# A change to a kernel

A Trainium2 kernel in raw Bass. Each change is traced through the code before it is run; then its result is given, and at the end why.

## The inputs

From the reference program:

~~~python
D_MODEL = 1024
BATCH = 1
SEQ = 1024
DEPTH = 1
GRID_W = 64
HEAD_DIM = 64
NA_HEADS = 4
NA_ROWS_MAX = 8
NA_COLS = 16
SWA_Q_HEADS = 8
SWA_KV_HEADS = 2
SWA_WINDOW = 128
SWA_BLOCK = 128
POOL_WINDOWS = (2, 4, 8, 16)
POOL_GROUP_DIM = 64
D_A = NA_HEADS * HEAD_DIM
D_B = SWA_Q_HEADS * HEAD_DIM
D_BKV = SWA_KV_HEADS * HEAD_DIM
D_C = len(POOL_WINDOWS) * POOL_GROUP_DIM
D_MIX = D_A + D_B + D_C
D_IN = 3 * D_A + D_B + 2 * D_BKV + D_C
N_GROUPS = 4
EXPERTS_PER_GROUP = 8
N_EXPERTS = N_GROUPS * EXPERTS_PER_GROUP
TOP_K_INNER = 2
D_EXPERT = 256
RMS_EPS = 1e-6
kernel_name = 'hybrid_natten_swa_pool_hmoe_encoder'
_drawn_inputs = setup_inputs
def setup_inputs(seed: int = 0) -> dict:
    key = jax.random.key(seed)
    ks = jax.random.split(key, 17)
    n = jax.random.normal
    f32 = jnp.float32
    return {
        'x': n(ks[0], (BATCH, SEQ, D_MODEL), f32),
        'norm1_g': 1.0 + 0.05 * n(ks[1], (DEPTH, D_MODEL), f32),
        'w_in': n(ks[2], (DEPTH, D_MODEL, D_IN), f32) * D_MODEL ** -0.5,
        'nat_bias': 0.2 * n(ks[3], (DEPTH, NA_HEADS, 2 * NA_ROWS_MAX - 1, 2 * NA_COLS - 1), f32),
        'swa_sink': n(ks[4], (DEPTH, SWA_Q_HEADS), f32),
        'pool_w': n(ks[5], (DEPTH, len(POOL_WINDOWS), POOL_GROUP_DIM, POOL_GROUP_DIM), f32) * POOL_GROUP_DIM ** -0.5,
        'pool_scale': 1.0 + 0.1 * n(ks[6], (DEPTH, D_C), f32),
        'w_out': n(ks[7], (DEPTH, D_MIX, D_MODEL), f32) * D_MIX ** -0.5,
        'norm2_g': 1.0 + 0.05 * n(ks[8], (DEPTH, D_MODEL), f32),
        'router_g_w': n(ks[9], (DEPTH, D_MODEL, N_GROUPS), f32) * D_MODEL ** -0.5,
        'router_g_b': 0.01 * n(ks[10], (DEPTH, N_GROUPS), f32),
        'router_e_w': n(ks[11], (DEPTH, D_MODEL, N_EXPERTS), f32) * D_MODEL ** -0.5,
        'router_e_b': 0.01 * n(ks[12], (DEPTH, N_EXPERTS), f32),
        'expert_w_gate': n(ks[13], (DEPTH, N_EXPERTS, D_MODEL, D_EXPERT), f32) * D_MODEL ** -0.5,
        'expert_w_up': n(ks[14], (DEPTH, N_EXPERTS, D_MODEL, D_EXPERT), f32) * D_MODEL ** -0.5,
        'expert_w_down': n(ks[15], (DEPTH, N_EXPERTS, D_EXPERT, D_MODEL), f32) * D_EXPERT ** -0.5,
        'final_g': 1.0 + 0.05 * n(ks[16], (D_MODEL,), f32),
    }
def setup_inputs(seed=0):
    import zlib
    import numpy as np
    out = dict(_drawn_inputs(seed))
    spreads = {}
    factors = {'swa_sink': 2.83, 'router_g_b': 3.567, 'router_e_b': 5.039}
    for name, (base, spread) in spreads.items():
        noise = np.random.default_rng([zlib.crc32(name.encode()), seed]).standard_normal(out[name].shape)
        drawn = base * np.exp(spread * noise) if base else spread * noise
        out[name] = __import__('jax').numpy.asarray(drawn.astype(out[name].dtype))
    for name, factor in factors.items():
        out[name] = (out[name] * factor).astype(out[name].dtype)
    return out
~~~

## The kernel

This version passes the check below. Parts that the changes do not touch are left out, as marked.

~~~python
from contextlib import ExitStack
import numpy as np
import concourse.bass as bass
from concourse import mybir
ALU = mybir.AluOpType
ACT = mybir.ActivationFunctionType
F32 = mybir.dt.float32
F32R = mybir.dt.float32r
I32 = mybir.dt.int32
U32 = mybir.dt.uint32
AX_X = mybir.AxisListType.X
P = 128
D = 1024
S = 1024
TT = S // P
KT = D // P
HD = 64
GRID_W = 64
ROWS = S // GRID_W
BW = GRID_W // TT
NA_HEADS, NA_ROWS, NA_COLS = 4, 8, 16
SWA_HEADS, SWA_KV, WINDOW = 8, 2, 128
POOL_WINDOWS = (2, 4, 8, 16)
PAD = 8
D_IN = 3 * NA_HEADS * HD + SWA_HEADS * HD + 2 * SWA_KV * HD + len(POOL_WINDOWS) * HD
MT = D_IN // P
# ... lines 27 to 29 left out
BIG = 1e30
CAP = 80
COLS = 80
N_OVF = (2 * S) // (CAP + 1)
# ... lines 34 to 36 left out
FILL_FIRST = (3, 4, 2, 2)
NOWHERE = 4096
LANES = 16
# ... lines 40 to 51 stand in the diff
POOL_OPS = 16
PE_TILES = (1, 2, 4, 6)
SUM_TILES = (0, 3, 5, 7)
# ... lines 55 to 59 left out
ORDER = [4, 0, 5, 1, 11, 12, 13, 2, 3, 10, 6, 7, 8, 9]
V_TILES = [4, 5, 11]
PROJ = [(0, 0), (1, 0), (0, 1), (1, 1)] + [(i, n) for i in range(2, 14) for n in range(2)]
# ... lines 63 to 75 left out
    for s, (kind, i, g, k0, nk) in enumerate(steps):
# ... lines 77 to 86 left out
        for j, it in enumerate(items):
            ticks[4 * s + 3 + lag + (4 * j) // len(items)].append(it)
    return steps, ticks
def encoder(nc, x, norm1_g, w_in, nat_tab, swa_sink, pool_w, pool_scale, w_out, norm2_g,
# ... lines 91 to 93 left out
    NU = 4 * len(steps)
    h2_d = nc.dram_tensor("h2_rows", [S, D], F32).ap()
    y_d = nc.dram_tensor("expert_rows", [2 * S, D], F32).ap()
    with ExitStack() as ctx:
        KB = 1024
# ... lines 99 to 101 left out
        def at(name, shape, dt, off):
            return nc.alloc_sbuf_tensor_at(name, shape, dt, offset=base + int(off))
        def sem(name):
            return ctx.enter_context(nc.semaphore(name))
# ... lines 106 to 109 left out
        GBC = o
# ... lines 111 to 117 left out
        mneg = at("mneg", [P, NU], F32, o); o += 4 * NU
# ... lines 119 to 125 left out
        iedge = at("iedge", [P, 2, 2 * PAD + 2], F32, o); o += 160
        dvals = at("dvals", [P, 2, 2 * TT], F32, o); o += 128
        g2T = at("g2T", [P, KT], F32, o); o += 32
# ... lines 129 to 134 stand in the diff
        xin = [at(f"xin{i}", [P, D], F32, TD + 4096 * i) for i in range(TT)]
        sqjunk = [at(f"sqjunk{i}", [P, D], F32, TMP + 4096 * i) for i in range(2)]
        rdiag = [at(f"rdiag{t}", [P, P], F32, CU + 32 + 512 * t) for t in range(TT)]
        rbc = at("rbc", [P, S], F32, GBC)
        hThi = at("hThi", [P, KT, S], F32R, H)
        hTlo = at("hTlo", [P, KT, S], F32R, H + 32 * KB)
        wraw = [at(f"wraw{i}", [P, KT, P], F32, W + 4096 * i) for i in range(2)]
        whi = [at(f"whi{i}", [P, KT, P], F32R, W + 8192 + 4096 * i) for i in range(2)]
        wlo = [at(f"wlo{i}", [P, KT, P], F32R, W + 16384 + 4096 * i) for i in range(2)]
        qa = at("qa", [P, 2, S], F32, Q)
        ka = at("ka", [P, 2, S], F32, Q + 8 * KB)
        kb = at("kb", [P, 2, S], F32, Q + 32 * KB)
        vtok = at("vtok", [P, TT, 3 * P], F32, V)
        cu = at("cu", [P, 2, S + 2 * PAD], F32, CU)
        g1rows = at("g1rows", [KT, P], F32, V)
        vT = [at(f"vT{i}", [P, S], F32, TMP + 4096 * i) for i in range(2)]
        te = at("te", [P, NA_HEADS, 3 * P], F32, TD)
# ... lines 152 to 159 stand in the diff
                for i, off in enumerate((H + 32 * KB + 18432, TD + 8 * KB, H + 32 * KB, H + 32 * KB + 9216))]
# ... lines 161 to 168 stand in the diff
        oThi = [at(f"oThi{t}", [P, KT, P], F32R, oslot[t]) for t in range(TT)]
# ... lines 170 to 176 stand in the diff
        hot = at("hot", [P, 2, 2, TG, N_EXP], F32, V)
        rt2 = at("rt2", [P, TT, N_EXP], F32, V + 2048)
        prod = at("prod", [P, 2, 2, TG * N_EXP], F32, V + 3072)
        rs = at("rs", [P, 24, 32], F32, V + 5120)
        row_hot = [at(f"row_hot{i}", [P, 2 * TG, CAP], F32, (H + 56 * KB, W + 49 * KB)[i]) for i in range(2)]
        tile_hot = [at(f"tile_hot{i}", [P, 2 * TG, 2, N_EXP], F32, (H + 61 * KB, W + 53 * KB)[i]) for i in range(2)]
        eoff = [H + 32 * KB, W + 24 * KB, W, H]
# ... lines 184 to 215 left out
        gdiag = [at(f"gdiag{i}", [P, P], F32, W + 32 * KB + 512 * i) for i in range(len(PE_TILES))]
        ps = ctx.enter_context(nc.psum_tensor("ps", [P, 8, 512], F32))
# ... lines 218 to 221 left out
        sq_done = sem("sq_done")
        small_done = sem("small_done")
# ... lines 224 to 230 stand in the diff
        w_in_s = [sem(f"w_in{i}") for i in range(2)]
        w_scaled = sem("w_scaled")
# ... lines 233 to 235 left out
        proj_out = sem("proj_out")
        vtr_done = sem("vtr_done")
        v_ready = sem("v_ready")
        zeroed = sem("zeroed")
        tab_in = sem("tab_in")
        pc_in = sem("pc_in")
# ... lines 242 to 250 stand in the diff
        recip_done = sem("recip_done")
        norm_p = sem("norm_p")
# ... lines 253 to 258 left out
        pool_step = sem("pool_step")
# ... lines 260 to 265 left out
        wolo_done = [sem(f"wolo_done{n}") for n in range(2)]
# ... lines 267 to 341 left out
        NA_STEPS = TT
# ... lines 343 to 350 left out
        def vbank(oi):
            return 6 + oi % 2 if oi < NA_STEPS else 6
        def chunk_ready(eng, n):
            if n >= 0:
                mine = by_vector(n)
# ... lines 356 to 363 stand in the diff
            return c if c < 4 else 4 + c % 4
        def pbuf(u):
            s = u // 4
            if s < NA_STEPS:
                return pna[s % 3][:, u % 4, 0:steps[s][4]]
            return pswa[s % 4][:, u % 4, 1:1 + steps[s][4]]
        def sbank(u):
            return u % 4
        def by_block(tokens):
            return tokens.rearrange("p (b r c) -> p r b c", b=TT, r=ROWS, c=BW)
        def half_rows(bank):
            return bank.rearrange("p (r b c) -> p r b c", r=ROWS // 2, b=TT, c=BW)
# ... lines 376 to 392 left out
        def evacuate_chunk(eng, copy, done, s, c):
            n = chunk_no[(s, c)]
            kind, i, g, k0, nk = steps[s]
            w = min(P, nk - c * P)
            eng.wait_ge(tr_done, n + 1)
            if kind == "na":
                if s >= 2:
                    eng.wait_ge(pv_done, vnum[(s - 2, last_chunk[s - 2])] + 1)
                copy(ptna[s % 2][0:w, c, :], ps[0:w, tbank(n), :]).then_inc(done, 1)
            else:
                before = NA_STEPS - 2 + i if i < 2 else NA_STEPS + 2 * (i - 2) + 1
                eng.wait_ge(pv_done, vnum[(before, last_chunk[before])] + 1)
                copy(ptswa[i % 2][c][:, g, :], ps[:, tbank(n), :]).then_inc(done, 1)
        @block.sync
        def _(sp):
# ... lines 408 to 439 left out
            sp.dma_start(te[:], nat_tab).then_inc(tab_in, 16)
            sp.dma_start(namask[:], c_namask).then_inc(tab_in, 16)
# ... lines 442 to 448 stand in the diff
                if c >= 8:
                    sp.wait_ge(wolo_done[(c - 4) // KT], (c - 4) % KT + 1)
                cols = slice(n * 512, (n + 1) * 512)
                dst = woraw[wo_buf(c)]
                if 2 <= k < 6:
                    for g in range(2):
                        r0 = 256 + (4 * g + k - 2) * HD
                        sp.dma_start(dst[g * HD:(g + 1) * HD, :], w_out[0, r0:r0 + HD, cols]).then_inc(wo_in[wo_count(c)], 16)
                else:
                    sp.dma_start(dst[:], w_out[0, k * P:(k + 1) * P, cols]).then_inc(wo_in[wo_count(c)], 32)
            def load_x1(t):
# ... lines 460 to 477 stand in the diff
            for k in range(4, KT):
                load_wo(1, k)
# ... lines 480 to 575 left out
        def _(pe):
# ... lines 577 to 597 left out
            def project(i, n, ks=range(KT)):
# ... lines 599 to 603 left out
                bank = ps[:, 4 + g % 4, :]
                cols = slice(n * 512, (n + 1) * 512)
# ... lines 606 to 621 left out
            def project_first(half):
                pe.wait_ge(w_split, 2)
                pe.wait_ge(lo_done, 4 * (half + 1))
                cols = slice(256 * half, 256 * half + 256)
# ... lines 626 to 658 left out
            def last_low():
                pe.wait_ge(w_split, 2 * MT)
                for n in range(2):
                    pe.wait_ge(proj_out, 2 * MT - 5 + n)
# ... lines 663 to 672 left out
            def scores(u):
                s, h = u // 4, u % 4
                kind, i, g, k0, nk = steps[s]
                if s < NA_STEPS:
                    if u >= 4:
                        pe.wait_ge(bias_done, u - 3)
                    q = qa[(h % 2) * HD:(h % 2 + 1) * HD, h // 2, i * P:(i + 1) * P]
                    k = ka[(h % 2) * HD:(h % 2 + 1) * HD, h // 2, k0:k0 + nk]
                    mm = nc.tensor.matmul(ps[:, sbank(u), 0:nk], q, k, start=True, stop=True)
# ... lines 682 to 695 stand in the diff
                w = min(P, steps[s][4] - c * P)
                if c == 0:
                    pe.wait_ge(norm_p, sum(not norm_by_vector(u) for u in range(4 * s + 4)))
                    pe.wait_ge(norm_v, sum(norm_by_vector(u) for u in range(4 * s + 4)))
                if n == na_chunks + FIRST_TWO:
                    pe.wait_ge(o_out, NA_STEPS)
# ... lines 702 to 707 left out
            def times_values(s, c):
                kind, i, g, k0, nk = steps[s]
# ... lines 710 to 713 left out
                if c == 0 and oi < 2:
                    pe.wait_ge(proj_out, 2 * MT - 1 + oi)
                if c == 0 and oi >= 2:
                    pe.wait_ge(o_out, oi - 1 if oi <= NA_STEPS else oi)
                bank = ps[:, vbank(oi), :]
# ... lines 719 to 730 left out
            def pooled(i, n):
                pe.wait_ge(pool_step, POOL_OPS)
# ... lines 733 to 736 left out
            pe.wait_ge(proj_out, PROJ.index((ORDER.index(3), 1)) + 1)
# ... lines 738 to 851 left out
            def gate_up(e):
                bank = ps[0:CAP, 2 + e % 2, :].rearrange("q (g f) -> q g f", g=2)
# ... lines 854 to 959 left out
        def _(act):
            act.dma_start(ident[:], c_sq[0]).then_inc(mats_in, 16)
            act.dma_start(g1rows[:], norm1_g[0].rearrange("(k p) -> k p", p=P)).then_inc(tab_in, 16)
            def square(t):
# ... lines 964 to 966 left out
                nc.scalar.activation(sqjunk[t % 2][:], xin[t][:], ACT.Square, scale=D ** -0.5, accum_out=stat[:, 0, t:t + 1]).then_inc(sq_done, 1)
            def high(t):
                for j in range(2):
                    b = 2 * t + j
# ... lines 971 to 1005 stand in the diff
                    act.wait_ge(proj_done, PROJ.index((0, 1)) + 1)
                    act.wait_ge(w_split, 4)
                nc.scalar.copy(whi[0][:], wraw[0][:]).then_inc(w_split, 1)
            def row_scales_copy(n):
                act.wait_ge(r_mm, n + 1)
                nc.scalar.copy(rbc[:, n * 512:(n + 1) * 512], ps[:, 2 + n, :]).then_inc(r_ready, 1)
# ... lines 1012 to 1019 left out
            for t in range(NX, TT):
                square(t)
# ... lines 1022 to 1032 stand in the diff
                buf = pbuf(u)
                if s >= NA_STEPS:
                    buf = pswa[s % 4][:, u % 4, 0:1 + steps[s][4]]
                nc.scalar.activation(buf, buf, ACT.Exp, bias=mneg[:, u:u + 1], scale=-1.0,
                                     accum_out=esum[:, u:u + 1]).then_inc(exp_done, 1)
            def o_evacuate(s):
                kind, i, g, _, _ = steps[s]
                oi = o_steps.index(s)
                act.wait_ge(pv_done, vnum[(s, last_chunk[s])] + 1)
                bank = ps[:, vbank(oi), :]
                if kind == "na":
                    dst = oT[:, 0:2, :].rearrange("p t (r b c) -> p t b r c", r=ROWS, b=TT, c=BW)[:, :, i]
                    src = bank[:, 0:2 * P].rearrange("p (t r c) -> p t r c", t=2, r=ROWS)
                else:
                    dst, src = oT[:, 2:6, i * P:(i + 1) * P], bank.rearrange("p (t q) -> p t q", t=4)
                nc.scalar.copy(dst, src).then_inc(o_out, 1)
            def wo_high(n, k):
                c = n * KT + k
                act.wait_ge(wo_in[wo_count(c)], 32 * max(c // 4, 1))
                nc.scalar.copy(wohi[n][:, k, :], woraw[wo_buf(c)][:]).then_inc(wohi_done[n], 1)
            pending = []
# ... lines 1054 to 1065 stand in the diff
                        for n in range(2):
                            act.wait_ge(pool_mm, 2 * i + n + 1)
                            nc.scalar.mul(oT[:, 6 + i, n * 512:(n + 1) * 512], ps[:, 2 * i + n, :],
# ... lines 1069 to 1087 left out
            def oT_high(t):
                nc.scalar.copy(oThi[t][:], oT[:, :, t * P:(t + 1) * P]).then_inc(oThi_done, 1)
# ... lines 1090 to 1094 left out
            for t in range(1, TT):
                if t == TT - 1:
                    act.wait_ge(wolo_done[0], KT)
                oT_high(t)
            def square2(t):
# ... lines 1100 to 1106 left out
                nc.scalar.activation(junk, x1[:, t, :], ACT.Square, scale=D ** -0.5, accum_out=stat[:, 2, t:t + 1]).then_inc(sq2_done, 1)
# ... lines 1108 to 1192 left out
            nc.scalar.copy(ysb[1][:, 0:512], ps[0:CAP, 6, :]).then_inc(y_out, 1)
            n_ovf = act.value_load(eid[0:1, N_OVF:N_OVF + 1], min_val=0, max_val=N_OVF)
            with act.If(n_ovf > 0):
                with act.Fori(0, N_OVF) as j:
                    with act.If(j < n_ovf):
# ... lines 1198 to 1204 left out
                        nc.scalar.copy(ysb[0][:, 0:512], ps[0:CAP, 4, :]).then_inc(v_ya, 1)
            for t in range(TT):
                if t in PE_TILES:
                    act.wait_ge(c_mm, PE_TILES.index(t) + 1)
                else:
                    act.wait_ge(c_sum, full_sum(t))
                nc.scalar.activation(fo[t][:].rearrange("p (n d) -> p n d", n=2), sum_of(t), ACT.Square, scale=D ** -0.5,
                                     accum_out=stat[:, 0, t:t + 1]).then_inc(c_sq_done, 1)
                act.wait_ge(c_sq_done, t + 1)
                nc.scalar.activation(stat[:, 1, t:t + 1], stat[:, 0, t:t + 1], ACT.Identity, bias=eps_col[:]).then_inc(c_eps, 1)
        @block.vector
        def _(dve):
# ... lines 1217 to 1228 stand in the diff
                                        ALU.mult).then_inc(w_scaled, 1)
            def low(t):
                for j in range(2):
                    b = 2 * t + j
                    dve.wait_ge(hi_done, b + 1)
                    nc.vector.tensor_tensor(hTlo[:, 4 * j:4 * j + 4, t * P:(t + 1) * P],
                                            ps[:, xbank(b), :].rearrange("p (c q) -> p c q", c=4),
                                            hThi[:, 4 * j:4 * j + 4, t * P:(t + 1) * P].bitcast(F32),
                                            ALU.subtract).then_inc(lo_done, 1)
            def values(v):
                for n in range(2):
                    dve.wait_ge(vtr_done, 2 * v + n + 1)
                    nc.vector.tensor_copy(vtok[:, 4 * n:4 * n + 4, v * P:(v + 1) * P],
                                          ps[:, (2 * v + n) % 4, :].rearrange("p (c q) -> p c q", c=4)).then_inc(v_ready, 1)
            def w_low(i):
                dve.wait_ge(w_split, 2 * i + 1)
                nc.vector.tensor_tensor(wlo[i % 2][:], wraw[i % 2][:], whi[i % 2][:].bitcast(F32), ALU.subtract).then_inc(w_split, 1)
# ... lines 1246 to 1251 stand in the diff
            dve.wait_ge(w_scaled, 1)
            w_scale(0)
# ... lines 1254 to 1264 left out
            low(6)
            low(7)
# ... lines 1267 to 1313 stand in the diff
            dve.wait_ge(te_ready, 1)
            dve.wait_ge(sink_set, 1)
            def bias_and_max(u):
                s, h = u // 4, u % 4
                kind, i, g, k0, nk = steps[s]
                dve.wait_ge(score_done, u + 1)
                if kind == "na":
                    if h == 0 and s >= 3:
                        dve.wait_ge(tr_done, chunk_no[(s - 3, last_chunk[s - 3])] + 1)
# ... lines 1323 to 1329 stand in the diff
                        before = s - 4 if s >= NA_STEPS + 4 else (5, 5, 6, 7)[s - NA_STEPS]
                        dve.wait_ge(tr_done, chunk_no[(before, last_chunk[before])] + 1)
                        nc.vector.tensor_copy(pswa[s % 4][:, :, 0], nsink[:, 4 * g:4 * g + 4]).then_inc(sink_set, 1)
                        dve.wait_ge(sink_set, 2 + s - NA_STEPS)
                    first = (k0 // P) - (i - 1)
                    nc.vector.tensor_tensor_reduce(
                        out=pbuf(u), in0=ps[:, sbank(u), 0:nk], in1=dist[:, first * P:first * P + nk],
                        scale=SLOPES[hh], scalar=nsink[:, hh:hh + 1], op0=ALU.add, op1=ALU.min,
                        accum_out=mneg[:, u:u + 1]).then_inc(bias_done, 1)
# ... lines 1339 to 1341 left out
            def wo_split(k):
# ... lines 1343 to 1345 left out
                nc.vector.tensor_copy(wohi[0][:, k, :], woraw[k][:]).then_inc(wohi_done[0], 1)
                dve.wait_ge(wohi_done[0], k + 1)
                nc.vector.tensor_tensor(wolo[0][:, k, :], woraw[k][:], wohi[0][:, k, :].bitcast(F32), ALU.subtract).then_inc(wolo_done[0], 1)
            for u, tick in enumerate(ticks):
                if u < NU:
                    bias_and_max(u)
                if 0 <= u - 1 < NU:
                    reciprocal(u - 1)
# ... lines 1354 to 1363 stand in the diff
                for kind, s, c in tick:
                    if kind == "T" and by_vector(chunk_no[(s, c)]):
                        evacuate_chunk(dve, nc.vector.tensor_copy, pt_v, s, c)
            def wo_low(n, k):
                c = n * KT + k
                dve.wait_ge(wohi_done[n], k + 1)
                nc.vector.tensor_tensor(wolo[n][:, k, :], woraw[wo_buf(c)][:], wohi[n][:, k, :].bitcast(F32),
                                        ALU.subtract).then_inc(wolo_done[n], 1)
            def oT_low(t):
                dve.wait_ge(oThi_done, t + 1)
                nc.vector.tensor_tensor(oTlo[t][:], oT[:, :, t * P:(t + 1) * P], oThi[t][:].bitcast(F32), ALU.subtract).then_inc(oTlo_done, 1)
# ... lines 1375 to 1379 left out
            def residual(g):
# ... lines 1381 to 1385 left out
                nc.vector.tensor_tensor(half, ps[:, g % 4, :], half, ALU.add).then_inc(x1_done, 1)
            def normalise2(t):
                dve.wait_ge(rstd_b, t + 1)
                nc.vector.scalar_tensor_tensor(out=h2[t % 2][:].rearrange("q (k p) -> q k p", k=KT),
                                               in0=x1[:, t, :].rearrange("q (p k) -> q k p", k=KT), scalar=stat[:, 3, t:t + 1],
                                               in1=gbc[:].rearrange("q (p k) -> q k p", k=KT),
                                               op0=ALU.mult, op1=ALU.mult).then_inc(h2_done, 1)
# ... lines 1393 to 1398 left out
            def last_raw(n):
                part = slice(64 * n, 64 * n + 64)
                nc.vector.tensor_tensor(h2[1][:].rearrange("q (k p) -> q k p", k=KT)[:, :, part],
                                        x1[:, TT - 1, :].rearrange("q (p k) -> q k p", k=KT)[:, :, part],
                                        gbc[:].rearrange("q (p k) -> q k p", k=KT)[:, :, part], ALU.mult).then_inc(h2_end, 1)
# ... lines 1404 to 1667 left out
            def finish(t):
                dve.wait_ge(rstd_a, TT + t + 1)
                nc.vector.scalar_tensor_tensor(out=fo[t][:].rearrange("p (n d) -> p n d", n=2), in0=sum_of(t), scalar=stat[:, 1, t:t + 1],
                                               in1=gbc[:].rearrange("p (n d) -> p n d", n=2),
                                               op0=ALU.mult, op1=ALU.mult).then_inc(c_out, 1)
# ... lines 1673 to 1685 left out
        def _(pool):
            gp = nc.gpsimd
# ... lines 1688 to 1690 left out
            def split_high(i):
                pool.wait_ge(w_scaled, i + 2)
                if i >= 2:
                    pool.wait_ge(proj_done, PROJ.index((i - 2, 1)) + 1)
                pool.wait_ge(w_split, 2 * i)
                gp.tensor_copy(whi[i % 2][:], wraw[i % 2][:]).then_inc(w_split, 1)
            def split_low(i):
                pool.wait_ge(w_split, 2 * i + 1)
                gp.tensor_tensor(wlo[i % 2][:], wraw[i % 2][:], whi[i % 2][:].bitcast(F32), ALU.subtract).then_inc(w_split, 1)
            gp.memset(neg_half[:], -0.5).then_inc(small_done, 1)
            gp.memset(eps_col[:], EPS).then_inc(small_done, 1)
            gp.memset(ones[:], 1.0).then_inc(small_done, 1)
            pool.wait_ge(small_done, 3)
            count = [3]
            def inverse_root(src, ready, n, done, t):
                pool.wait_ge(ready, n)
                gp.tensor_scalar(stat[:, src + 1, t:t + 1], stat[:, src, t:t + 1], EPS, None, ALU.add).then_inc(small_done, 1)
                count[0] += 1
                pool.wait_ge(small_done, count[0])
                gp.tensor_tensor(stat[:, src + 1, t:t + 1], stat[:, src + 1, t:t + 1], neg_half[:], ALU.pow).then_inc(done, 1)
            for t in range(TT):
                if t == 2:
                    split_high(1)
                inverse_root(0, sq_done, t + 1, rstd_a, t)
            pool.dma_start(iedge[:], c_iedge).then_inc(pc_in, 16)
            pool.dma_start(dvals[:], c_dest).then_inc(pc_in, 16)
            pool.wait_ge(zeroed, 3)
            for g in range(4):
                half = slice((g % 2) * HD, (g % 2 + 1) * HD)
                pool.dma_start(pwd[half, g // 2, (g % 2) * HD:(g % 2 + 1) * HD], pool_w[0, g]).then_inc(pc_in, 16)
            for i in range(3, MIX_FROM):
                split(i)
            low, high, full, seq = slice(0, HD), slice(HD, P), slice(0, P), slice(PAD, PAD + S)
            def pair_sum(dst, src, rows, a, b, lo, hi):
                return lambda: gp.tensor_tensor(dst[rows, PAD + lo:PAD + hi], src[rows, PAD + lo + a:PAD + hi + a],
# ... lines 1726 to 1741 left out
            done = 0
            def mix(n):
                nonlocal done
                for _ in range(n):
                    if done < POOL_OPS:
                        pooling[done]().then_inc(pool_step, 1)
                        done += 1
                        pool.wait_ge(pool_step, done)
            for i in range(MIX_FROM, MT):
                split(i)
                if i == MIX_FROM:
                    pool.wait_ge(pc_in, 16 * 6)
                    pool.wait_ge(proj_out, PROJ.index((ORDER.index(13), 1)) + 1)
# ... lines 1755 to 1757 left out
            for u in range(NU):
                if not norm_by_vector(u):
                    pool.wait_ge(recip_done, u + 1)
                    gp.tensor_scalar(pbuf(u), pbuf(u), esum[:, u:u + 1], None, ALU.mult).then_inc(norm_p, 1)
# ... lines 1762 to 1771 stand in the diff
            pool.wait_ge(oTlo_done, TT)
            for k in range(KT):
                c = KT + k
                pool.wait_ge(wo_in[wo_count(c)], 32 * max(c // 4, 1))
                gp.tensor_copy(wohi[1][:, k, :], woraw[wo_buf(c)][:]).then_inc(wohi_done[1], 1)
                pool.wait_ge(wohi_done[1], k + 1)
                gp.tensor_tensor(wolo[1][:, k, :], woraw[wo_buf(c)][:], wohi[1][:, k, :].bitcast(F32),
                                 ALU.subtract).then_inc(wolo_done[1], 1)
# ... lines 1780 to 1796 left out
            def scatter(e):
# ... lines 1798 to 1800 left out
                gp.indirect_dma_start(y_d, bass.IndirectOffsetOnAxis(ap=idx[:, 0, EXPERT_AT[e]:EXPERT_AT[e] + 1].bitcast(U32), axis=0), ysb[e % 2][:], None,
                                      bounds_check=bound(bound_y, 2 * S - 1), oob_is_err=False).then_inc(y_put[e % 2], 16)
# ... lines 1803 to 1814 left out
            with pool.If(n_ovf > 0):
                pool.wait_ge(v_lists, 2)
                with pool.Fori(0, N_OVF) as j:
                    with pool.If(j < n_ovf):
                        pool.wait_ge(y_put[0], j * 16 + 16 * (N_EXP // 2))
                        gp.tensor_copy(tokc[:], idx_o[:, 1, bass.ds(j, 1)]).then_inc(v_idx, 1)
                        gp.tensor_copy(destc[:], idx_o[:, 0, bass.ds(j, 1)]).then_inc(v_idx, 1)
                        pool.wait_ge(v_idx, 2 * j + 2)
                        gp.indirect_dma_start(xg[0][0:CAP, :], None, h2_d, bass.IndirectOffsetOnAxis(ap=tokc[:].bitcast(U32), axis=0),
                                              bounds_check=bound(bound_x, S - 1), oob_is_err=False).then_inc(v_x, 16)
                        pool.wait_ge(v_ya, j + 1)
                        pool.wait_ge(v_yv, j + 1)
                        gp.indirect_dma_start(y_d, bass.IndirectOffsetOnAxis(ap=destc[:].bitcast(U32), axis=0), ysb[0][:], None,
                                              bounds_check=bound(bound_y, 2 * S - 1), oob_is_err=False).then_inc(y_put[0], 16)
            for t in range(TT):
                pool.wait_ge(c_eps, t + 1)
                gp.tensor_tensor(stat[:, 1, t:t + 1], stat[:, 1, t:t + 1], neg_half[:], ALU.pow).then_inc(rstd_a, 1)
def block_offsets():
    q, k = np.arange(P)[:, None], np.arange(3 * P)[None]
    kr = (k % P) // BW
    return kr - q // BW, BW * (k // P - 1) + k % BW - q % BW, kr
def constants():
    f = np.float32
    sq = np.stack([np.eye(P), np.ones((P, P)), np.triu(np.ones((P, P)), 1)]).astype(f)
    dr, dc, kr = block_offsets()
# ... lines 1840 to 1846 stand in the diff
    t = np.arange(S)
    for g, w in enumerate(POOL_WINDOWS):
        cnt = np.clip(t + w // 2, 0, S) - np.clip(t - w // 2, 0, S)
        rows = slice((g % 2) * HD, (g % 2 + 1) * HD)
        iedge[rows, g // 2, 0:PAD] = w / cnt[:PAD]
        iedge[rows, g // 2, PAD:2 * PAD] = w / cnt[-PAD:]
        iedge[rows, g // 2, 2 * PAD] = 1.0 / w
# ... lines 1854 to 1886 left out
~~~

## The check

Each version is built for the chip and then run in the instruction-level simulator with its race detector on. The run must end, and the outputs must be finite and agree with the reference within bounds. A version can fail by a data race, a semaphore race, a deadlock, NaN or inf, wrong values, a read of memory that it has not written, or a refusal by the build. The simulator fills memory that was never written with NaN and refuses most reads of bytes that still belong to an earlier tile. The race detector takes semaphore waits and drains, with what follows from them, as order. Queue order serves between TensorE's matmuls and transposes, except in the row-tile case below; on another engine it does not order a compute instruction's write after an earlier compute instruction's read, whatever the distance. It also counts as data races, when nothing orders them, two engines on one PSUM bank and 32-partition quadrant, reads included; two matmuls from different row tiles of one tiling mode into one bank and quadrant; and two Pool instructions in which different Q7 cores both read or both write the same 16 partitions, the cores being counted from each operand's start partition. A wait on an engine's compute instruction covers its earlier compute instructions. Most reads of SBUF or PSUM bytes last written under another tensor's name are refused, padding included.

## Change 1, to the kernel above

~~~diff
--- before.py
+++ after.py
@@ -40,12 +40,9 @@
 RING = 4
 MAGIC = 12582912.0
 MIX_FROM = 8
-KHI_AT = 26
-KLO_AT = (26, 30)
 FIRST_TWO = 4
 GROUP = 2
-LAST_SCALED = (4, 8)
-LAST_QUERIES = (5, 9)
+LAST_QUERIES = (4, 8)
 SLOPES = tuple(2.0 ** -(h + 1) for h in range(SWA_HEADS))
 POOL_LAG = 2
 WO_EARLY = 4
@@ -129,6 +126,7 @@
         g1T = at("g1T", [P, KT], F32, o); o += 32
         neg_half = at("neg_half", [P, 1], F32, o); o += 32
         eps_col = at("eps_col", [P, 1], F32, o); o += 32
+        qscale = at("qscale", [P, SWA_HEADS // 2], F32, o); o += 32
         PERSIST = 11 * KB + 128
         assert o <= PERSIST, o
         TD, H, W, Q, V, CU, TMP = PERSIST, 47 * KB, 111 * KB, 135 * KB, 175 * KB, 187 * KB, 195 * KB + 256
@@ -152,8 +150,7 @@
         ti = at("ti", [P, NA_HEADS, 3 * P], F32, TD + 6 * KB)
         namask = at("namask", [P, 2, 3 * P], F32, TD + 15 * KB)
         dist = at("dist", [P, 3 * P], F32, TD + 23 * KB)
-        qplace = [Q + 16 * KB + 4096 * h for h in range(4)] + [TD + 25 * KB, TD + 29 * KB, W, H + 60 * KB]
-        qs = [at(f"qs{h}", [P, S], F32R, qplace[h]) for h in range(SWA_HEADS)]
+        qs = at("qs", [P, SWA_HEADS // 2, S], F32, Q + 16 * KB)
         oT = at("oT", [P, KT, S], F32, H)
         pna = [at(f"pna{i}", [P, 4, 3 * P], F32, H + 32 * KB + i * 9216) for i in range(3)]
         pswa = [at(f"pswa{i}", [P, 4, 3 * P + 1], F32, off)
@@ -161,8 +158,6 @@
         ptna = [at(f"ptna{i}", [P, 5, 512], F32, W + 4 * KB + i * 10 * KB) for i in range(2)]
         ptswa = [[at(f"ptswa{i}_{c}", [P, 2, 512], F32, W + 4 * KB * (1 + 3 * i + c) if 3 * i + c < 5 else Q) for c in range(3)]
                  for i in range(2)]
-        khi = at("khi", [P, 2, S], F32R, TMP)
-        klo = at("klo", [P, 2, S], F32R, H + 24 * KB)
         pa = at("pa", [P, S + 2 * PAD], F32, TMP)
         pb = at("pb", [P, S + 2 * PAD], F32, TMP + 4160)
         oslot = [W + 8 * KB * (t + 3) if t < 3 else W + 8 * KB * (t - 3) if t < 6 else W + 8 * KB * t for t in range(TT)]
@@ -170,7 +165,7 @@
         oTlo = [at(f"oTlo{t}", [P, KT, P], F32R, oslot[t] + 4 * KB) for t in range(TT)]
         wohi = [at(f"wohi{n}", [P, KT, 512], F32R, H + 32 * KB * (1 - n)) for n in range(2)]
         wolo = [at(f"wolo{n}", [P, KT, 512], F32R, H + 32 * KB * (1 - n) + 16 * KB) for n in range(2)]
-        woraw = [at(f"woraw{i}", [P, 512], F32, (TD + 15 * KB, Q + 32 * KB, V)[i // 4] + 2048 * (i % 4)) for i in range(12)]
+        woraw = [at(f"woraw{i}", [P, 512], F32, (TD + 15 * KB, TD + 25 * KB, V)[i // 4] + 2048 * (i % 4)) for i in range(12)]
         x1 = at("x1", [P, TT, D], F32, TD)
         h2 = [at(f"h2{i}", [P, D], F32, CU + 4096 * i) for i in range(2)]
         x1T = [at(f"x1T{i}", [P, KT, P], F32, TMP + 4096 * i) for i in range(2)]
@@ -224,7 +219,7 @@
         rstd_a = sem("rstd_a")
         r_mm = sem("r_mm")
         r_ready = sem("r_ready")
-        proj_scaled = sem("proj_scaled")
+        k_scaled = sem("k_scaled")
         xtr_done = sem("xtr_done")
         hi_done = sem("hi_done")
         lo_done = sem("lo_done")
@@ -242,9 +237,7 @@
         te_ready = sem("te_ready")
         ti_ready = sem("ti_ready")
         sink_set = sem("sink_set")
-        khi_done = sem("khi_done")
-        klo_done = sem("klo_done")
-        qhi_done = sem("qhi_done")
+        qscale_set = sem("qscale_set")
         score_done = sem("score_done")
         bias_done = sem("bias_done")
         exp_done = sem("exp_done")
@@ -356,8 +349,8 @@
                 eng.wait_ge(pt_v if mine else pt_a, sum(by_vector(m) == mine for m in range(n + 1)))
         def norm_by_vector(u):
             return u % 8 in ((1, 3, 6) if u < 4 * NA_STEPS else (3, 6))
-        def query_scale(m, side):
-            return -(HD ** -0.5) / SLOPES[2 * (m - 6) + side]
+        def query_scale(h):
+            return -(HD ** -0.5) / SLOPES[h]
         def wo_buf(c):
             return c if c < 8 else 8 + c % 4
         def wo_count(c):
@@ -442,7 +435,7 @@
             sp.dma_start(dist[:], c_alibi).then_inc(tab_in, 16)
             for i in range(4, MT):
                 load_w(i)
-            sp.wait_ge(proj_scaled, 2 * MT)
+            sp.wait_ge(proj_out, 2 * MT)
             sp.dma_start(gbc[:], norm2_g.partition_broadcast(P)).then_inc(g_in, 16)
             def load_wo(n, k):
                 c = n * KT + k
@@ -460,18 +453,16 @@
                 if t >= NX:
                     sp.wait_ge(x_in[t % NX], 16 * (TT // NX + 1))
                 sp.dma_start(x1[:, t, :], x[0, t * P:(t + 1) * P, :]).then_inc(x_in[t % NX], 16)
-            sp.wait_ge(bias_done, 4 * NA_STEPS)
-            for k in range(4):
-                load_wo(0, k)
-            sp.wait_ge(klo_done, SWA_KV)
-            sp.wait_ge(score_done, 4 * (NA_STEPS + SWA_KV))
-            for k in range(4, KT):
+            sp.wait_ge(te_ready, 1)
+            for k in range(KT):
                 load_wo(0, k)
             sp.wait_ge(o_out, len(o_steps))
             for t in range(3):
                 load_x1(t)
             sp.wait_ge(wolo_done[0], 4)
             for t in range(3, TT):
+                if t == 6:
+                    sp.wait_ge(wolo_done[0], KT)
                 load_x1(t)
                 if t < 7:
                     load_wo(1, t - 3)
@@ -682,14 +673,9 @@
                 else:
                     pe.wait_ge(bias_done, u - 3)
                     hh = 4 * g + h
-                    q = qs[hh][:, i * P:(i + 1) * P]
-                    if i == 0:
-                        mm = nc.tensor.matmul(ps[:, sbank(u), 0:nk], q.bitcast(F32), kb[:, g, k0:k0 + nk], start=True, stop=True)
-                    else:
-                        if hh == 0:
-                            pe.wait_ge(klo_done, SWA_KV)
-                        nc.tensor.matmul(ps[:, sbank(u), 0:nk], q, khi[:, g, k0:k0 + nk], start=True, stop=False)
-                        mm = nc.tensor.matmul(ps[:, sbank(u), 0:nk], q, klo[:, g, k0:k0 + nk], start=False, stop=True)
+                    rows = slice((hh % 2) * HD, (hh % 2 + 1) * HD)
+                    mm = nc.tensor.matmul(ps[:, sbank(u), 0:nk], qs[rows, hh // 2, i * P:(i + 1) * P], kb[rows, g, k0:k0 + nk],
+                                          start=True, stop=True)
                 mm.then_inc(score_done, 1)
             def transposes(s, c):
                 n = chunk_no[(s, c)]
@@ -971,35 +957,14 @@
                     act.wait_ge(xtr_done, b + 1)
                     nc.scalar.copy(hThi[:, 4 * j:4 * j + 4, t * P:(t + 1) * P],
                                    ps[:, xbank(b), :].rearrange("p (c q) -> p c q", c=4)).then_inc(hi_done, 1)
-            def projected(i, n):
-                m, g = ORDER[i], PROJ.index((i, n))
-                act.wait_ge(proj_scaled, g + 1)
-                bank = ps[:, 4 + g % 4, :]
-                cols = slice(n * 512, (n + 1) * 512)
-                rows8 = slice(n * ROWS // 2, (n + 1) * ROWS // 2)
-                if m in V_TILES:
-                    v = V_TILES.index(m)
-                    if v >= 2:
-                        act.wait_ge(vtr_done, 2)
-                    if v < 2:
-                        nc.scalar.copy(by_block(vT[v][:])[:, rows8], half_rows(bank)).then_inc(proj_out, 1)
-                    else:
-                        nc.scalar.copy(vT[0][:, cols], bank).then_inc(proj_out, 1)
-                elif m < 2:
-                    nc.scalar.mul(by_block(qa[:, m, :])[:, rows8], half_rows(bank), -(HD ** -0.5)).then_inc(proj_out, 1)
-                elif m < 4:
-                    nc.scalar.copy(by_block(ka[:, m - 2, :])[:, rows8], half_rows(bank)).then_inc(proj_out, 1)
-                elif m < 10:
+            def keys_doubled(n):
+                g = PROJ.index((ORDER.index(10), n))
+                act.wait_ge(k_scaled, n + 1)
+                for gg in range(2):
                     for side in range(2):
-                        rows = slice(side * HD, (side + 1) * HD)
-                        nc.scalar.mul(qs[2 * (m - 6) + side][rows, cols], bank[rows, :], query_scale(m, side)).then_inc(qhi_done, 1)
-                elif m == 10:
-                    for gg in range(2):
-                        for side in range(2):
-                            a = nc.scalar.copy(kb[side * HD:(side + 1) * HD, gg, cols], bank[gg * HD:(gg + 1) * HD, :])
-                    a.then_inc(proj_out, 1)
-                else:
-                    nc.scalar.copy(cu[:, m - 12, PAD + n * 512:PAD + (n + 1) * 512], bank).then_inc(proj_out, 1)
+                        a = nc.scalar.copy(kb[side * HD:(side + 1) * HD, gg, n * 512:(n + 1) * 512],
+                                           ps[gg * HD:(gg + 1) * HD, 4 + g % 4, :])
+                a.then_inc(proj_out, 1)
             def w_high(i):
                 act.wait_ge(w_scaled, i + 2)
                 if i == 2:
@@ -1022,11 +987,9 @@
                 high(t)
             row_scales_copy(0)
             row_scales_copy(1)
-            for i, n in PROJ[0:3]:
-                projected(i, n)
             w_high(2)
-            for i, n in PROJ[3:-2]:
-                projected(i, n)
+            keys_doubled(0)
+            keys_doubled(1)
             def exponentials(u):
                 s = u // 4
                 act.wait_ge(bias_done, u + 1)
@@ -1054,12 +1017,6 @@
             for u, tick in enumerate(ticks):
                 if u < NU:
                     exponentials(u)
-                if u in LAST_QUERIES:
-                    projected(*PROJ[2 * MT - 2 + LAST_QUERIES.index(u)])
-                g = u - KHI_AT
-                if g in range(SWA_KV):
-                    act.wait_ge(pool_step, POOL_OPS)
-                    nc.scalar.copy(khi[:, g, :], kb[:, g, :]).then_inc(khi_done, 1)
                 if u == NU + POOL_LAG:
                     act.wait_ge(const_in, 16 * 9)
                     for i in range(2):
@@ -1217,12 +1174,33 @@
             def row_scale_diagonal(t):
                 dve.wait_ge(rstd_a, t + 1)
                 nc.vector.tensor_scalar(rdiag[t][:], ident[:], stat[:, 1, t:t + 1], None, ALU.mult).then_inc(diag_made, 1)
-            def scaled(g):
-                n = PROJ[g][1]
+            def projected(g):
+                i, n = PROJ[g]
+                m, cols = ORDER[i], slice(n * 512, (n + 1) * 512)
+                rows8 = slice(n * ROWS // 2, (n + 1) * ROWS // 2)
                 dve.wait_ge(r_ready, n + 1)
                 dve.wait_ge(proj_done, g + 1)
-                bank = ps[:, 4 + g % 4, :]
-                nc.vector.tensor_tensor(bank, bank, rbc[:, n * 512:(n + 1) * 512], ALU.mult).then_inc(proj_scaled, 1)
+                bank, r = ps[:, 4 + g % 4, :], rbc[:, cols]
+                if m in V_TILES:
+                    v = V_TILES.index(m)
+                    if v < 2:
+                        nc.vector.tensor_tensor(by_block(vT[v][:])[:, rows8], half_rows(bank), half_rows(r), ALU.mult).then_inc(proj_out, 1)
+                    else:
+                        dve.wait_ge(vtr_done, 2)
+                        nc.vector.tensor_tensor(vT[0][:, cols], bank, r, ALU.mult).then_inc(proj_out, 1)
+                elif m < 4:
+                    dst = (qa, ka)[m // 2][:, m % 2, :]
+                    nc.vector.tensor_tensor(by_block(dst)[:, rows8], half_rows(bank), half_rows(r), ALU.mult).then_inc(proj_out, 1)
+                elif m < 10:
+                    if g == 2 * MT - 8:
+                        dve.wait_ge(proj_out, g)
+                        dve.wait_ge(qscale_set, SWA_HEADS)
+                    nc.vector.scalar_tensor_tensor(out=qs[:, m - 6, cols], in0=bank, scalar=qscale[:, m - 6:m - 5], in1=r,
+                                                   op0=ALU.mult, op1=ALU.mult).then_inc(proj_out, 1)
+                elif m == 10:
+                    nc.vector.tensor_tensor(bank, bank, r, ALU.mult).then_inc(k_scaled, 1)
+                else:
+                    nc.vector.tensor_tensor(cu[:, m - 12, PAD + n * 512:PAD + (n + 1) * 512], bank, r, ALU.mult).then_inc(proj_out, 1)
             def w_scale(i):
                 dve.wait_ge(w_in_s[i % 2], 16 * (i // 2 + 1))
                 nc.vector.tensor_tensor(wraw[i % 2][:], wraw[i % 2][:], g1T[:].unsqueeze(2).to_broadcast([P, KT, P]),
@@ -1246,6 +1224,8 @@
             nc.vector.memset(cu[:, :, 0:PAD], 0.0).then_inc(zeroed, 1)
             nc.vector.memset(cu[:, :, PAD + S:PAD + S + PAD], 0.0).then_inc(zeroed, 1)
             nc.vector.memset(pwd[:], 0.0).then_inc(zeroed, 1)
+            for h in range(SWA_HEADS):
+                nc.vector.memset(qscale[(h % 2) * HD:(h % 2 + 1) * HD, h // 2:h // 2 + 1], query_scale(h)).then_inc(qscale_set, 1)
             low(0)
             dve.wait_ge(g_in, 16)
             nc.vector.tensor_copy(g1T[:], ps[:, 3, 0:KT]).then_inc(w_scaled, 1)
@@ -1267,47 +1247,36 @@
             for t in range(4, TT):
                 row_scale_diagonal(t)
             w_scale(2)
-            scaled(0)
-            scaled(1)
+            projected(0)
+            projected(1)
             w_scale(3)
-            scaled(2)
+            projected(2)
             w_low(2)
-            scaled(3)
+            projected(3)
             values(0)
             w_scale(4)
-            scaled(4)
-            scaled(5)
+            projected(4)
+            projected(5)
             w_scale(5)
             dve.wait_ge(tab_in, 16 * 4)
             dve.wait_ge(zeroed, 3)
-            nc.vector.tensor_tensor(ti[:], namask[:, 0, :].unsqueeze(1).to_broadcast([P, NA_HEADS, 3 * P]), te[:],
-                                    ALU.subtract).then_inc(ti_ready, 1)
-            dve.wait_ge(ti_ready, 1)
-            nc.vector.tensor_tensor(te[:], namask[:, 1, :].unsqueeze(1).to_broadcast([P, NA_HEADS, 3 * P]), te[:],
-                                    ALU.subtract).then_inc(te_ready, 1)
+            for n, tab, done in ((0, ti, ti_ready), (1, te, te_ready)):
+                if n:
+                    dve.wait_ge(ti_ready, n)
+                nc.vector.scalar_tensor_tensor(out=tab[:], in0=te[:], scalar=HD ** 0.5,
+                                               in1=namask[:, n, :].unsqueeze(1).to_broadcast([P, NA_HEADS, 3 * P]),
+                                               op0=ALU.mult, op1=ALU.subtract).then_inc(done, 1)
             dve.wait_ge(const_in, 16 * 9)
             nc.vector.tensor_scalar(nsink[:], nsink[:], -1.0, None, ALU.mult).then_inc(sink_set, 1)
             nc.vector.tensor_tensor(rw[:], rw[:], g2T[:].unsqueeze(2).to_broadcast([P, KT, NR]), ALU.mult).then_inc(rw_scaled, 1)
             for i in range(3, 10):
-                scaled(2 * i)
-                scaled(2 * i + 1)
+                projected(2 * i)
+                projected(2 * i + 1)
                 if i in (3, 5):
                     values(i // 2)
                 w_scale(i + 3)
-            def queries_low(g):
-                i, n = PROJ[g]
-                m, cols = ORDER[i], slice(n * 512, (n + 1) * 512)
-                first = PROJ.index((ORDER.index(6), 0))
-                for side in range(2):
-                    rows, other = slice(side * HD, (side + 1) * HD), slice((1 - side) * HD, (2 - side) * HD)
-                    dve.wait_ge(qhi_done, 2 * (g - first) + side + 1)
-                    a = nc.vector.scalar_tensor_tensor(out=qs[2 * (m - 6) + side][other, cols], in0=ps[rows, 4 + g % 4, :],
-                                                       scalar=query_scale(m, side), in1=qs[2 * (m - 6) + side][rows, cols].bitcast(F32),
-                                                       op0=ALU.mult, op1=ALU.subtract)
-                a.then_inc(proj_out, 1)
             for g in range(2 * MT - 8, 2 * MT - 2):
-                scaled(g)
-                queries_low(g)
+                projected(g)
                 if g == 2 * MT - 7:
                     w_scale(13)
             dve.wait_ge(hTlo_read, 1)
@@ -1323,7 +1292,8 @@
                     first = k0 // P - (i - 1)
                     tab = (ti if nk == 3 * P else te)[:, h, first * P:first * P + nk]
                     nc.vector.tensor_tensor_reduce(
-                        out=pbuf(u), in0=ps[:, sbank(u), 0:nk], in1=tab, scale=1.0, scalar=BIG, op0=ALU.add, op1=ALU.min, accum_out=mneg[:, u:u + 1]).then_inc(bias_done, 1)
+                        out=pbuf(u), in0=ps[:, sbank(u), 0:nk], in1=tab, scale=-(HD ** -0.5), scalar=BIG, op0=ALU.add, op1=ALU.min,
+                        accum_out=mneg[:, u:u + 1]).then_inc(bias_done, 1)
                 else:
                     hh = 4 * g + h
                     if h == 0:
@@ -1354,10 +1324,8 @@
                     if norm_by_vector(u - 1):
                         dve.wait_ge(recip_done, u)
                         nc.vector.tensor_scalar(pbuf(u - 1), pbuf(u - 1), esum[:, u - 1:u], None, ALU.mult).then_inc(norm_v, 1)
-                if u in LAST_SCALED:
-                    scaled(2 * MT - 2 + LAST_SCALED.index(u))
                 if u in LAST_QUERIES:
-                    queries_low(2 * MT - 2 + LAST_QUERIES.index(u))
+                    projected(2 * MT - 2 + LAST_QUERIES.index(u))
                 if u == NU + POOL_LAG:
                     for k in range(WO_EARLY):
                         wo_split(k)
@@ -1762,10 +1730,6 @@
                 if u % 5 == 4 and done < POOL_OPS:
                     pool.wait_ge(norm_p, sum(not norm_by_vector(x) for x in range(u + 1)))
                     mix(1)
-                if u in KLO_AT:
-                    g = KLO_AT.index(u)
-                    pool.wait_ge(khi_done, g + 1)
-                    gp.tensor_tensor(klo[:, g, :], kb[:, g, :], khi[:, g, :].bitcast(F32), ALU.subtract).then_inc(klo_done, 1)
             pool.wait_ge(pool_out, 4)
             pool.wait_ge(o_out, NA_STEPS + 1)
             gp.tensor_copy(oThi[0][:], oT[:, :, 0:P]).then_inc(oThi_done, 1)
@@ -1840,7 +1804,7 @@
     r0 = np.clip(np.arange(P) // BW - NA_ROWS // 2, 0, ROWS - NA_ROWS)[:, None]
     row_in = (kr >= r0) & (kr < r0 + NA_ROWS)
     col_in = (dc >= -(NA_COLS // 2)) & (dc < NA_COLS // 2)
-    namask = np.stack([np.where(row_in & col_in, 0.0, BIG), np.where(row_in, 0.0, BIG)], axis=1).astype(f)
+    namask = np.stack([np.where(row_in & col_in, 0.0, 8 * BIG), np.where(row_in, 0.0, 8 * BIG)], axis=1).astype(f)
     diff = np.abs(np.arange(3 * P)[None] - np.arange(P)[:, None] - P).astype(f)
     dist = np.where(diff <= WINDOW, diff, f(BIG)).astype(f)
     iedge = np.zeros((P, 2, 2 * PAD + 2), f)
~~~

### Trace

1. The hunks, in order.
- Constants: `KHI_AT`, `KLO_AT`, `LAST_SCALED` go; `LAST_QUERIES` becomes (4, 8).
- `qscale` [P, 4] is new, 32 bytes. The eight `qs` tensors become one F32 tensor at Q+16K. `khi` and `klo` go. `woraw[4..7]` moves from Q+32K to TD+25K.
- Semaphores: `k_scaled` and `qscale_set` come; `proj_scaled`, `khi_done`, `klo_done`, `qhi_done` go.
- `query_scale` now takes a head.
- SP: `gbc` waits on `proj_out`; early `load_wo` waits on `te_ready`; `load_x1(6)` waits `wolo_done[0]` = 8.
- PE: SWA scores become one 64-row fp32 matmul.
- ACT: `projected` goes; `keys_doubled` copies K only.
- DVE: `projected` evacuates banks 4..7; the bias tables and the NA reduce scale change.
- Pool: the `klo` block goes. Host: the mask becomes 8·BIG.

2. SBUF places. `qs` takes 4·1024·4 = 16K, Q+16K to Q+32K, between `ka` (ends at Q+16K) and `kb` (Q+32K to Q+40K = V). `woraw[4..7]` takes TD+25K to TD+33K; `dist` ends at TD+24.5K, and TD+33K is 44K+128, below H = 47K. The 32 bytes of `qscale` count against `assert o <= PERSIST`; the lines that form most of `o` are left out, so that total cannot be formed.

3. Who may still use TD+15K..23K and TD+25K..33K when the loads start? `namask` is read by the `ti` and `te` builds; `te_ready` comes from the second, which itself waits on `ti_ready`. `xin[3..7]` was read by `square` and by the PE transposes; DVE waited on `rstd_a` and `hi_done` before reaching the tables, so `te_ready` carries both. `pswa[1]` ends at TD+8K+6160, below TD+15K. Closed.

4. x1 over `woraw`. `x1[3..5]` covers TD+12K..24K, buffers 0..3: wait `wolo_done[0]` ≥ 4. `x1[6]` and `x1[7]` cover TD+24K..32K, buffers 4..7: wait 8. The wolo op of k waits on `wohi_done`, so both readers of `woraw[k]` are covered. Is there a cycle? The loads at t = 3..6 are c = 8..11, with buffers at V and waits `wolo_done[0]` ≥ 5..8. The splits of c = 4..7 need only loads issued before `o_out`. In the printed code nothing in them needs x1. The `wo_in` counts (32, then 64, then 96) stay ordered, since c = 8 is loaded only after c = 4 was consumed.

5. `proj_out` has two incrementing engines. DVE increments for g = 0..17 (i = 0..8). Tile 10 is `ORDER` index 9, g = 18 and 19: DVE increments `k_scaled`, ACT then increments `proj_out` to 19 and 20. Can ACT's increment stand in for DVE's 18th? ACT waits on `k_scaled`, a DVE instruction after g = 17, and a wait covers earlier ones. Can DVE's g = 20 increment overtake ACT? `if g == 2 * MT - 8` is g == 20, and it waits `proj_out` ≥ 20. The total is 18+2+8 = 28, as SP expects. Each value has one possible author.

6. Banks 4..7. g = 18 is in bank 6 and 19 in bank 7; DVE multiplies in place, ACT reads after `k_scaled` n+1. The release of bank 6 for g = 22 needs count 19, ACT's first. The wait in `project` is left out, but `last_low` asks 23 and 24, matching g = 26 and 27 reusing the banks of 22 and 23. The first PV in bank 6 waits 27, the second in bank 7 waits 28: exactly g = 26 and 27.

7. Progress. DVE at tick 4 runs `projected(26)`, at tick 8 `projected(27)`; the old code finished these at ticks 5 and 9, so any PE wait is met no later in tick order. Could a PE value transpose need a count that DVE has not reached? The old ACT count could not exceed the number of `scaled` calls, and the new one reaches the same number at the same DVE place. For g = 20 DVE waits on ACT, whose `keys_doubled` stands after `w_high(2)`. That needs `w_scaled` ≥ 4 (`w_scale(2)`), `proj_done` ≥ 3 and `w_split` ≥ 4, none depending on a later DVE step. DVE's `w_low(2)` needs `w_split` 5 from `w_high(2)`; no cycle.

8. DVE destinations. `vT` overlays `sqjunk`, written by ACT; DVE's `r_ready` wait comes after ACT's squares. `vT[0]` for tile 11 waits `vtr_done` 2. `pa` overlays `vT[0]`; Pool waits `proj_out` 14, a DVE increment after `values(2)`, so after the last transposes of `vT[0]`. `cu` overlays `rdiag`; DVE has waited on `r_ready` 2, which follows the matmuls. `rbc` is read last at g = 27, and `gbc` waits 28.

9. Operands. The blocked `tensor_tensor` views have three free dims (8, 8, 8), which fits the three 3-D patterns the Trainium skill gives for that instruction, and only one input lies in PSUM. All PSUM writes are fp32. `qscale` is written by eight memsets at partitions 0 or 64; `qscale_set` ≥ 8 precedes the first read, and both halves of every column are filled.

10. SWA scores. Head hh has rows (hh%2)·64 and column hh//2 of `qs`, from tile 6+hh//2. `kb[rows, g]` holds group g in both halves, by the four copies of `keys_doubled`. For hh = 5: rows 64..127, column 2, g = 1. Do different row tiles meet in one bank? The bank is u%4 = h, and hh%2 = h%2, so a bank keeps one row tile for NA and SWA, and `bias_done` ≥ u−3 separates uses. `qs` and `kb` are complete: PE waited on 28 at the second PV, before SWA steps.

11. Values. SWA: (−qk/(8·slope) + dist)·slope = −qk/8 + slope·dist, as before. This also fixes that `scale` multiplies after the add. NA: (qk + 8·te − mask)·(−1/8) = −qk/8 − te + mask/8, and mask/8 is BIG. The old value was −qk/8 + mask − te. 8e30 is finite in fp32. `te` is rewritten in place only after `ti_ready`. Full fp32 operands lose nothing against the hi/lo split.

12. Waits lost with removed blocks. PE loses `klo_done`, ACT `khi`'s `pool_step` and the `proj_scaled` waits. Does ACT still know that `whi`/`wlo` are free when writing `ptna`? It waits `tr_done`, a PE instruction. PE order carries this; oT tiles 6 and 7, where `klo` lay, now have no competing reader. `oThi[2]`, `oThi[6]` and `oThi[7]` overlay `qs` and `kb`; ACT writes them after exponentials of every u, which follow all scores.

13. Weighing. No fault is found. The riskiest new access is the shared `proj_out` with ACT's read of banks 6 and 7, closed by `dve.wait_ge(proj_out, g)` at g = 20. What remains open is the unprinted sum behind the `PERSIST` assert and the unprinted PE waits. The forecast is that the version passes.

Verdict before the run: it passes the check (chance of passing: 84 in 100).

### Result

The version passed the check. It also gave the right result on a Trainium2 chip.

## Why change 1 passed

A near version failed with a data race:

~~~text
RaceCondition: Serialization hazard (Pool instruction with Q7 core 4 writing SBUF partitions 64-79 then Pool instruction with Q7 core 0 writing SBUF partitions 64-79): the earlier instruction is Pool instruction #25 and engine Pool is only synchronized with Pool instructions through #24 when the current instruction issues; two Q7 cores both reading, or both writing, the same 16 SBUF partitions at the same time can corrupt data and hang the Pool engine (seen on trn2 hardware). Make the Pool engine wait for the earlier instruction's completion before it issues the current one.
Earlier instruction:
[cut]
~~~

From that version to this one:

~~~diff
--- before.py
+++ after.py
@@ -1225,4 +1225,6 @@
             nc.vector.memset(cu[:, :, PAD + S:PAD + S + PAD], 0.0).then_inc(zeroed, 1)
             nc.vector.memset(pwd[:], 0.0).then_inc(zeroed, 1)
+            for h in range(SWA_HEADS):
+                nc.vector.memset(qscale[(h % 2) * HD:(h % 2 + 1) * HD, h // 2:h // 2 + 1], query_scale(h)).then_inc(qscale_set, 1)
             low(0)
             dve.wait_ge(g_in, 16)
@@ -1679,6 +1681,4 @@
                     split_high(1)
                 inverse_root(0, sq_done, t + 1, rstd_a, t)
-            for h in range(SWA_HEADS):
-                gp.memset(qscale[(h % 2) * HD:(h % 2 + 1) * HD, h // 2:h // 2 + 1], query_scale(h)).then_inc(qscale_set, 1)
             pool.dma_start(iedge[:], c_iedge).then_inc(pc_in, 16)
             pool.dma_start(dvals[:], c_dest).then_inc(pc_in, 16)
~~~

The most fragile point is the new table `qscale`. Its odd heads write from start partition 64: `qscale[(h % 2) * HD:(h % 2 + 1) * HD, ...]`.

The near version issued these memsets as `gp.memset` straight after the `inverse_root` loop. By the settled rule, Q7 cores are counted from the operand's start partition. So the h = 1 memset puts core 0 on partitions 64-79. The last `inverse_root` write, a `tensor_tensor` with `ALU.pow` on all 128 partitions, puts core 4 there. Pool waits only on `small_done`, which the preceding add raised. The pow raises `done`, and Pool does not wait for it before the memsets.

The message fits: core 4 writing 64-79, then core 0 writing 64-79, with Pool synchronized through #24 and the earlier instruction being #25. The pow at t = 7 is likely #25 and the h = 1 memset likely the later one, since the cut message names neither. The h = 0 memset starts at partition 0, so its cores agree with the pow's.

In the passing version `nc.vector.memset(qscale[...]...)` runs on the Vector engine, which has no Q7 cores. Its reader is on the same engine and is guarded by `dve.wait_ge(qscale_set, SWA_HEADS)`. The core-counting rule comes from the check and the message. The version also ran correctly on a chip.

The trace in hindsight. The forecast was right. No single step decided it; steps 5, 6, 8 and 9 closed the main risks: shared `proj_out`, bank release, overlays and `qscale`. Step 9 recorded the start partitions 0 or 64 and the fill before the read. It never asked which engine writes `qscale`, nor how Pool cores would map there, which is the risk the near version met. Step 13 named `proj_out` as riskiest instead. Steps 7, 10 and 12 leaned on left-out lines for tick lag and PE order. The result settles the `PERSIST` assert that step 2 left open, and shows that the unprinted PE waits suffice for the checker.

To carry over. When a change adds half-height writes starting at partition 64, check which engine issues them. On Pool, for compute instructions, count the Q7 cores from that start and require a completion wait or an explicit drain after any preceding unwaited full-height Pool compute instruction.
